# A change to a kernel

A Trainium2 kernel in raw Bass. Each change is traced through the code before it is run; then its result is given, and at the end why.

## The inputs

From the reference program:

~~~python
D_MODEL = 1024
BATCH = 1
SEQ = 512
DEPTH = 2
N_MIXERS = 2
N_RET_LAYERS = (DEPTH + 1) // 2
N_CONV_LAYERS = DEPTH // 2
RET_HEADS = 4
RET_DK = 256
RET_DV = 512
RET_QK = RET_HEADS * RET_DK
RET_V = RET_HEADS * RET_DV
RET_IN = 2 * RET_QK + 2 * RET_V
RET_CHUNK = 128
ROPE_BASE = 10000.0
CONV_WIDTH = 31
MOE_GROUPS = 4
MOE_EXPERTS_PER_GROUP = 8
MOE_EXPERTS = MOE_GROUPS * MOE_EXPERTS_PER_GROUP
MOE_TOPK = 2
MOE_FF = 512
MOE_BLOCK = 128
NORM_EPS = 1e-6
kernel_name = "hybrid_retention_conformer_hmoe"
_drawn_inputs = setup_inputs
def setup_inputs(seed: int = 0) -> dict:
    key = jax.random.key(seed)
    ks = iter(jax.random.split(key, 32))
    D = D_MODEL
    f32 = jnp.float32
    def nrm(shape, scale):
        return jax.random.normal(next(ks), shape, f32) * scale
    x = jax.random.normal(next(ks), (BATCH, SEQ, D), f32)
    offs = jax.random.randint(next(ks), (BATCH, 1), 0, 1024, dtype=jnp.int32)
    positions = (jnp.arange(SEQ, dtype=jnp.int32)[None, :] + offs).astype(jnp.int32)
    return {
        "x": x,
        "positions": positions,
        "norm_mix_g": 1.0 + nrm((DEPTH, D), 0.01),
        "norm_ffn_g": 1.0 + nrm((DEPTH, D), 0.01),
        "ret_w_in": nrm((N_RET_LAYERS, D, RET_IN), D ** -0.5),
        "ret_head_g": 1.0 + nrm((N_RET_LAYERS, RET_V), 0.01),
        "ret_w_out": nrm((N_RET_LAYERS, RET_V, D), RET_V ** -0.5),
        "conv_w_pw1": nrm((N_CONV_LAYERS, D, 2 * D), D ** -0.5),
        "conv_b_pw1": nrm((N_CONV_LAYERS, 2 * D), 0.01),
        "conv_w_dw": nrm((N_CONV_LAYERS, CONV_WIDTH, D), CONV_WIDTH ** -0.5),
        "conv_b_dw": nrm((N_CONV_LAYERS, D), 0.01),
        "conv_ln_g": 1.0 + nrm((N_CONV_LAYERS, D), 0.01),
        "conv_ln_b": nrm((N_CONV_LAYERS, D), 0.01),
        "conv_w_pw2": nrm((N_CONV_LAYERS, D, D), D ** -0.5),
        "conv_b_pw2": nrm((N_CONV_LAYERS, D), 0.01),
        "moe_w_rg": nrm((DEPTH, D, MOE_GROUPS), D ** -0.5),
        "moe_b_rg": nrm((DEPTH, MOE_GROUPS), 0.01),
        "moe_w_re": nrm((DEPTH, D, MOE_EXPERTS), D ** -0.5),
        "moe_b_re": nrm((DEPTH, MOE_EXPERTS), 0.01),
        "moe_w_gate": nrm((DEPTH, MOE_EXPERTS, D, MOE_FF), D ** -0.5),
        "moe_w_up": nrm((DEPTH, MOE_EXPERTS, D, MOE_FF), D ** -0.5),
        "moe_w_down": nrm((DEPTH, MOE_EXPERTS, MOE_FF, D), MOE_FF ** -0.5),
        "final_norm_g": 1.0 + nrm((D,), 0.01),
    }
def setup_inputs(seed=0):
    import zlib
    import numpy as np
    out = dict(_drawn_inputs(seed))
    spreads = {}
    factors = {'ret_head_g': 12.794,
     'conv_b_pw1': 3.908,
     'conv_b_dw': 3.539,
     'conv_ln_g': 33.315,
     'conv_ln_b': 32.31,
     'conv_b_pw2': 21.432,
     'moe_b_rg': 15.118,
     'final_norm_g': 32.057,
     'norm_ffn_g': 5.572,
     'moe_b_re': 4.593}
    for name, (base, spread) in spreads.items():
        noise = np.random.default_rng([zlib.crc32(name.encode()), seed]).standard_normal(out[name].shape)
        drawn = base * np.exp(spread * noise) if base else spread * noise
        out[name] = jnp.asarray(drawn.astype(out[name].dtype))
    for name, factor in factors.items():
        out[name] = (out[name] * factor).astype(out[name].dtype)
    return out
~~~

## The kernel

This version passes the check below. Parts that the changes do not touch are left out, as marked.

~~~python
from contextlib import ExitStack
import numpy as np
import concourse.bass as bass
from concourse import mybir
ALU = mybir.AluOpType
ACT = mybir.ActivationFunctionType
F32 = mybir.dt.float32
F32R = mybir.dt.float32r
I32 = mybir.dt.int32
U32 = mybir.dt.uint32
AX = mybir.AxisListType.X
P = 128
S = 512
D = 1024
NT = S // P
KT = D // P
HEADS, DK, DV = 4, 256, 512
QK, RV = HEADS * DK, HEADS * DV
WIDTH = 31
PAD = WIDTH - 1
NG, NPG = 4, 8
NE = NG * NPG
FF = 512
NL = 2
EPS = 1e-6
BLK = 32
QW = D // 4
GRP = 8
NBLK = 72
BIG = 1.0e6
FAR = 1.0e30
SLOT = 4096
NSLOT = 6
NWT = 4
TILES = 8
C_ID, C_TRI, C_ONE, C_IOTA, C_MOD = 0, 128, 256, 384, 456
C_INV, C_QOFF, C_REV4, C_REV32, C_A = 584, 585, 586, 590, 622
C_EYE, C_HALVES, NCONST = 630, 662, 698
G_MIX, G_FFN, G_HEAD, B_PW1, B_DW, LN_G, LN_B, W_DW = 0, 16, 32, 48, 64, 72, 80, 88
G_ROWS = W_DW + KT * WIDTH
NPAR = G_ROWS + NL * KT
DEPTH = 3
LOOPED = NE // DEPTH * DEPTH
ROUNDS = 2
HELD = (15, 13)
DIAGS = 16
TWO_PI = 6.283185307179586
PI = 3.1415925
ROUND = 12582912.0
TURN = (6.28125, 0.0019350051879882812, 3.0199159819567e-07)
class Link:
    def __init__(self, eng, sem):
        self.eng, self.sem, self.n = eng, sem, 0
    def sent(self, ins):
        ins.then_inc(self.sem, 1)
        self.n = self.n + 1
    def wait(self):
        self.eng.wait_ge(self.sem, self.n)
    def done(self, ins):
        self.sent(ins)
        self.wait()
def program(nc, x_in, pos_in, const_in, decay_in, par_in, w_qk, w_v, w_g, w_out, w_pw1, w_pw2, b_pw2,
            w_router, b_router, w_gu0, w_gu1, w_down, g_final, tok_in, out):
    with ExitStack() as ctx:
        def sb(name, shape, dt=F32):
            return ctx.enter_context(nc.sbuf_tensor(name, shape, dt))
        def sem(name):
            return ctx.enter_context(nc.semaphore(name))
        def sems(name, n):
            return [sem(f"{name}{i}") for i in range(n)]
        def next_tensor():
            return -(-nc.sbuf_base // 32) * 32
        ps = ctx.enter_context(nc.psum_tensor("ps", [P, 8, 512], F32))
# ... lines 74 to 87 left out
        par = sb("par", [P, NPAR])
# ... lines 89 to 106 left out
        def over(name, shape, under, words):
            return nc.alloc_sbuf_tensor_at(name, shape, F32R, offset=under + 4 * words)
        hT_hi = over("hT_hi", [P, KT, S], hT_at, 0)
        w_hi = over("w_hi", [P, NWT, 512], ring_at, 4 * SLOT)
        w_lo = over("w_lo", [P, NWT, 512], ring_at, 4 * SLOT + NWT * 512)
        hT_lo = over("hT_lo", [P, KT, S], ring_at, 5 * SLOT)
        oT_hi = over("oT_hi", [P, NT, S], area_a_at, 2048)
        oT_lo = over("oT_lo", [P, NT, S], area_c_at, 2048)
# ... lines 115 to 188 left out
        hThi_ready, hTlo_ready, oTlo_ready = sem("hThi_ready"), sem("hTlo_ready"), sem("oTlo_ready")
# ... lines 190 to 192 left out
        sc_mm, pv_mm, tr_mm = (sem(n) for n in ("sc_mm", "pv_mm", "tr_mm"))
        rot_ready, sT_ready, on_ready, x_added = (
            sem(n) for n in ("rot_ready", "sT_ready", "on_ready", "x_added"))
        v_ready, sg_ready, oroot_ready, oT_ready = (
            sem(n) for n in ("v_ready", "sg_ready", "oroot_ready", "oT_ready"))
# ... lines 198 to 205 left out
        def both(name):
            return sems(name, NL)
# ... lines 208 to 217 left out
        def expert_base(l, s):
            experts = len(range(s // 3, NE, DEPTH))
            return after_ret[s] + l * (16 * experts + in_conv[s])
        slots_of = [(0, 1, 2), (3, 4, 5), (6, 7, 8)]
        in_conv = [32, 32, 16, 16, 0, 0, 0, 0, 0]
        ret_tiles = HEADS * 4 * TILES
        pw1_tiles = 4 * TILES
        def diagonal(c, n):
            return diag[:, c, n, :] if n < DIAGS else diag_more[:, (n - DIAGS) * KT + c, :]
        def tile_column(output, k):
            return (k % 4) * D + (k // 4) * 512 if output else k * 512
# ... lines 229 to 231 left out
        def _(sp):
            def load_slot(s, w):
                sp.dma_start(places[s], w).then_inc(slot_loaded[s], 16)
# ... lines 235 to 258 left out
            def first_experts(l, tiles):
                sources = [(w_gu0, 0), (w_gu1, 0), (w_down, 0), (w_gu0, 1), (w_gu1, 1), (w_down, 1)]
                for s, (w, e) in enumerate(sources):
                    if s < 4:
                        sp.wait_ge(lo_ready, tiles[s])
                    elif s == 4:
                        sp.wait_ge(tile_used, NWT + tiles[4])
                    load_slot(s, w[l, e])
            first_experts(0, [ret_tiles - n * TILES for n in (3, 2, 1, 0, 0)])
            for l in range(NL):
# ... lines 269 to 301 left out
                if l == 0:
                    total = sp.value_load(cum[0:1, NE:NE + 1], min_val=NE, max_val=NBLK - 1)
                    last = sp.value_load(cum[0:1, NE - 1:NE], min_val=1, max_val=NBLK - 1)
                    for j in range(4):
                        if j == 2:
                            sp.wait_ge(y_mm[l], last)
                        else:
                            sp.wait_ge(gu_mm[l], last if j < 2 else total)
                        load_slot(j, w_pw1[j])
                if l == 0:
                    for n in range(2):
                        sp.wait_ge(lo_ready, ret_tiles + (n + 1) * TILES)
                        load_slot(n, w_pw2[n])
                    split = ret_tiles + pw1_tiles
                    sp.wait_ge(lo_ready, split)
                    load_slot(3, w_gu0[1, 1])
                    sp.wait_ge(conv_mm, ROUNDS)
                    load_slot(2, w_down[1, 0])
                    sp.wait_ge(hTlo_ready, 3 * KT)
                    load_slot(6, w_gu0[1, 2])
                    load_slot(7, w_gu1[1, 2])
                    sp.wait_ge(lo_ready, split + TILES)
                    load_slot(0, w_gu0[1, 0])
                    sp.wait_ge(lo_ready, split + 2 * TILES)
                    load_slot(1, w_gu1[1, 0])
                    sp.wait_ge(tile_used, NWT + split + 2 * TILES)
                    load_slot(4, w_gu1[1, 1])
                    load_slot(5, w_down[1, 1])
# ... lines 330 to 334 left out
        def _(pool):
            def split_lo(n, place, s, at):
                pool.wait_ge(hi_ready, n + 1)
                nc.gpsimd.tensor_tensor(w_lo[:, place, :], ring[:, s, at:at + 512],
                                        w_hi[:, place, :].bitcast(F32), ALU.subtract).then_inc(lo_ready, 1)
            with pool.Fori(0, HEADS) as h:
                for s in range(4):
# ... lines 342 to 360 left out
        def _(act):
            link = Link(act, act_link)
            def norm_roots(n, x_ready):
                for i in range(NT):
                    x_ready(i)
                    link.done(nc.scalar.activation(xn[:, i, :], x[:, i, :], ACT.Square, accum_out=ss[:, i:i + 1]))
                    nc.scalar.activation(rt[:, i:i + 1], ss[:, i:i + 1], ACT.Sqrt, bias=eps,
                                         scale=1.0 / D).then_inc(root_ready, 1)
            def split_hi(n, place, s, at):
                act.wait_ge(tile_used, n + 1)
                nc.scalar.copy(w_hi[:, place, :], ring[:, s, at:at + 512]).then_inc(hi_ready, 1)
            def norm_hi(n, m, gain, tiles=range(KT)):
                for k in tiles:
                    act.wait_ge(hT_mm, KT * n + k + 1)
                    nc.scalar.activation(hT_hi[:, k, :], ps[:, k, :], ACT.Copy,
                                         scale=par[:, gain + k:gain + k + 1]).then_inc(hThi_ready, 1)
            def first_half(added, count):
                for i in range(NT):
                    act.wait_ge(added, count + i + 1)
                    link.sent(nc.scalar.activation(area_a[:, i * 512:(i + 1) * 512], x[:, i, 0:512], ACT.Square,
                                                   accum_out=ss_first[:, i:i + 1]))
                link.wait()
                link.done(nc.scalar.activation(ss_bias, ss_first, ACT.Identity, bias=eps, scale=1.0 / D))
            def turned_x(n, added, count):
                def turned(k):
                    act.wait_ge(hT_mm, KT * n + k + 1)
                    nc.scalar.copy(hT[:, k, :], ps[:, k, :]).then_inc(hT_even, 1)
                def second_half(i):
                    act.wait_ge(added, count + i + 1)
                    link.sent(nc.scalar.activation(area_a[:, 2048 + i * 512:2048 + (i + 1) * 512], x[:, i, 512:D],
                                                   ACT.Square, accum_out=ss[:, i:i + 1]))
                def root(i):
                    nc.scalar.activation(rt[:, i:i + 1], ss[:, i:i + 1], ACT.Sqrt, bias=ss_bias[:, i:i + 1],
                                         scale=1.0 / D).then_inc(root_ready, 1)
# ... lines 395 to 407 left out
            def expert_norm(l):
                nc.scalar.activation(small[:, 40:41], small[:, 0:1], ACT.Exp)
                act.wait_ge(rstd_ready[l], 1)
                for i in range(NT):
                    nc.scalar.activation(xn[:, i, :], x[:, i, :], ACT.Copy, scale=rstd[:, i:i + 1]) \
                        .then_inc(xn_ready, 1)
            def expert_blocks(l):
# ... lines 415 to 424 left out
                with act.Fori(0, total) as t:
                    act.wait_ge(gu_mm[l], t + 1)
                    nc.scalar.activation(sg_e[:, :], ps[:, 2, 0:P], ACT.Silu).then_inc(silu_ready[l], 1)
                    act.wait_ge(y_mm[l], t + 1)
                    act.wait_ge(second_mm[l], t + 1)
                    nc.scalar.activation(y_hi[:, :], ps[:, 3, P:P + QW], ACT.Copy,
                                         scale=slots[:, bass.ds(t + NBLK, 1)]).then_inc(y_rounded[l], 1)
            act.dma_start(par[:, :], par_in).then_inc(par_loaded, 16)
            act.wait_ge(pad_zero, 1)
            nc.scalar.activation(small[:, 40:41], small[:, 0:1], ACT.Copy, scale=small[:, 1:2])
            act.wait_ge(par_loaded, 16)
            norm_hi(0, 0, G_MIX, range(0, 2))
            for h in range(HEADS):
                A, B = banks_of[h % 2]
                def split(s, first, last):
                    for k in range(first, last):
                        split_hi(4 * TILES * h + (s * TILES + k), k % NWT, s, tile_column(s == 3, k))
# ... lines 442 to 452 left out
                if h == 0:
# ... lines 454 to 458 left out
                    link.wait()
                    nc.scalar.activation(x_rt, x_ss, ACT.Sqrt, bias=eps, scale=1.0 / D).then_inc(x_root_ready, 1)
                split(0, NWT, TILES)
                if h == 0:
# ... lines 463 to 479 left out
                    nc.scalar.activation(sg[:, i, :], ps[:, A + i, :], ACT.Silu, scale=x_rstd[:, i:i + 1]) \
                        .then_inc(sg_ready, 1)
                for i in range(NT):
                    act.wait_ge(pv_mm, 4 * h + (i + 1))
                    nc.scalar.activation(squares[:, i, :], ps[:, B + i, :], ACT.Square,
                                         accum_out=ss[:, i:i + 1]).then_inc(act_head, 1)
                    act.wait_ge(act_head, 4 * h + (i + 1))
                    nc.scalar.activation(rt[:, i:i + 1], ss[:, i:i + 1], ACT.Sqrt, bias=x_eps[:, i:i + 1],
                                         scale=1.0 / DV).then_inc(oroot_ready, 1)
                for f in range(NT):
                    act.wait_ge(tr_mm, 4 * h + (f + 1))
                    nc.scalar.activation(oT_hi[:, f, :], ps[:, A + f, :], ACT.Copy,
                                         scale=par[:, 4 * h + G_HEAD + f:4 * h + G_HEAD + f + 1]).then_inc(oT_ready, 1)
                split(3, NWT, TILES)
            first_half(x_added, 8 * HEADS)
            turned_x(1, x_added, 8 * HEADS + 4)
            expert_norm(0)
            expert_blocks(0)
            def split_conv(first, last):
                for n in range(first, last):
                    if n % TILES == 0:
                        s = n // TILES % 4
                        act.wait_ge(slot_loaded[s], expert_base(1, s) - in_conv[s] + (16 if n < pw1_tiles else 32))
                    split_hi(ret_tiles + n, n % NWT, n // TILES % 4, tile_column(False, n % TILES))
            split_conv(0, 2)
            nc.scalar.activation(small[:, 40:41], small[:, 0:1], ACT.Sqrt)
            norm_roots(1, lambda i: act.wait_ge(combined, i + 1))
            norm_hi(2, 1, G_MIX + KT, range(0, KT // 2))
            split_conv(2, NWT)
            norm_hi(2, 1, G_MIX + KT, range(KT // 2, KT))
            split_conv(NWT, TILES)
            for j in range(4):
                split_conv((j + 1) * TILES, (j + 1) * TILES + NWT)
                act.wait_ge(tile_used, ret_tiles + (j + 1) * TILES + NWT)
                for c in (2 * j, 2 * j + 1):
                    if c >= 2:
                        act.wait_ge(u_ready, c - 1)
                    nc.scalar.activation(sig[:, c % 2, :], ps[:, 4 * (j % 2) + 2 + c % 2, :], ACT.Sigmoid,
                                         bias=par[:, B_PW1 + KT + c:B_PW1 + KT + c + 1]).then_inc(sig_ready, 1)
                if j < 3:
                    split_conv((j + 1) * TILES + NWT, (j + 2) * TILES)
            act.wait_ge(conv_mm, 1)
            for c in range(4):
                nc.scalar.activation(z[:, c, :], ps[:, c, :], ACT.Identity,
                                     bias=par[:, B_DW + c:B_DW + c + 1]).then_inc(z_ready, 1)
            act.wait_ge(half_mm, 1)
            nc.scalar.copy(sums, ps[:, 0, :]).then_inc(half_ready, 1)
            act.wait_ge(shift_mm, 1)
            nc.scalar.activation(shift, ps[:, 1, :], ACT.Copy, scale=-2.0 / (BLK * D)).then_inc(shift_ready, 1)
            for c in range(4):
                act.wait_ge(shifted, c + 1)
                nc.scalar.activation(z_squares[:, c, :], z[:, c, :], ACT.Square).then_inc(squared, 1)
            act.wait_ge(conv_mm, 2)
            for c in (4, 5):
                nc.scalar.activation(z[:, c, :], ps[:, c, :], ACT.Identity,
                                     bias=par[:, B_DW + c:B_DW + c + 1]).then_inc(z_ready, 1)
            for c in (4, 5):
                act.wait_ge(z_ready, c + 1)
                nc.scalar.activation(z_squares[:, c, :], z[:, c, :], ACT.Square).then_inc(squared, 1)
            nc.scalar.activation(small[:, 40:41], small[:, 0:1], ACT.Sqrt)
            act.wait_ge(var_ready, 1)
            nc.scalar.activation(ln_root, ln_var, ACT.Sqrt, bias=eps).then_inc(lnroot_ready, 1)
            act.wait_ge(mean_mm, 1)
            nc.scalar.activation(mean.rearrange("p (g s) -> p g s", g=4), ps[:, 4:8, 0:P], ACT.Copy,
                                 scale=1.0 / BLK).then_inc(mean_ready, 1)
            for k in range(KT):
                act.wait_ge(zn_ready, k + 1)
                nc.scalar.activation(z[:, k, :], z[:, k, :], ACT.Silu, bias=par[:, LN_B + k:LN_B + k + 1],
                                     scale=par[:, LN_G + k:LN_G + k + 1]).then_inc(zh_ready, 1)
                act.wait_ge(zh_ready, k + 1)
                nc.scalar.copy(hT_hi[:, k, :], z[:, k, :]).then_inc(hThi_ready, 1)
            split_conv(pw1_tiles + NWT, pw1_tiles + 2 * TILES)
            nc.scalar.activation(small[:, 40:41], small[:, 0:1], ACT.Sqrt)
            first_half(x2_added, 0)
            turned_x(3, x2_added, NT)
            expert_norm(1)
            expert_blocks(1)
            nc.scalar.activation(small[:, 40:41], small[:, 0:1], ACT.Sqrt)
            norm_roots(3, lambda i: act.wait_ge(combined, NT + i + 1))
        @block.tensor
        def _(pe):
            def turn_norm(n):
                for i in range(NT):
                    pe.wait_ge(xn_ready, 4 * (n - 1) + i + 1)
                    for k in range(KT):
                        last = nc.tensor.transpose(ps[:, k, i * P:(i + 1) * P], xn[:, i, k * P:(k + 1) * P], ident)
                        if i == NT - 1:
                            last.then_inc(hT_mm, 1)
            def turn_x(added, count):
                for k in range(KT):
                    for i in range(NT):
                        if k == 0:
                            pe.wait_ge(added, count - NT)
                        elif k == KT // 2:
                            pe.wait_ge(added, count - NT + i + 1)
                        last = nc.tensor.transpose(ps[:, k, i * P:(i + 1) * P], x[:, i, k * P:(k + 1) * P], ident)
                    last.then_inc(hT_mm, 1)
            def stay_awake(bank, times):
                for _ in range(times):
                    nc.tensor.matmul(ps[:, bank, :], ident, const[:, 0:512], start=True, stop=True)
            def three(at, lhs, rhs, start, stop):
                nc.tensor.matmul(at, lhs[0], rhs[0], start=start, stop=False)
                nc.tensor.matmul(at, lhs[0], rhs[1], start=False, stop=False)
                return nc.tensor.matmul(at, lhs[1], rhs[0], start=False, stop=stop)
            def product(number, bank, weights_stand, operand=None, begin=True, last=True, tiles=range(TILES),
                        split=None, turned=None, done=None):
                tokens = operand or (hT_hi, hT_lo)
                for k in tiles:
                    w = (w_hi[:, k % NWT, :], w_lo[:, k % NWT, :])
                    pe.wait_ge(lo_ready, number(k) + 1)
                    if split is not None:
                        pe.wait_ge(hThi_ready, split[0] + k + 1)
                        pe.wait_ge(hTlo_ready, split[0] + k + 1)
                    if turned is not None:
                        pe.wait_ge(oT_ready, turned + (k + 1))
                        pe.wait_ge(oTlo_ready, turned + (k + 1))
                    row = k % 4 if operand else k
                    for m in range(4):
                        if split is not None and k == tiles[0] and 0 < m < split[1]:
                            pe.wait_ge(hTlo_ready, split[0] + m + 1)
                        cols = slice(m * P, (m + 1) * P)
                        start, stop = begin and k == tiles[0], last and k == tiles[-1]
                        if weights_stand:
                            ins = three(ps[:, bank + m, :], [t[:, cols] for t in w], [t[:, row, :] for t in tokens],
                                        start, stop)
                        else:
                            ins = three(ps[:, bank + m, :], [t[:, row, cols] for t in tokens], w, start, stop)
                        if done is not None and k == tiles[-1] and m < 3:
                            ins.then_inc(done, 1)
                    ins.then_inc(tile_used, 1)
            def pick_rows(l, t):
                pe.wait_ge(rows_known[l], t + 1)
                if not (isinstance(t, int) and t == 0):
                    pe.wait_ge(staged[l], t)
                for i in range(NT):
                    for g in range(4):
                        last = nc.tensor.matmul(ps[32 * g:32 * g + 32, 0, 0:QW], block_rows[:, i, :],
                                                xn[:, i, g * QW:(g + 1) * QW],
                                                start=(i == 0), stop=(i == NT - 1), tile_position=(0, 32 * g))
                last.then_inc(pick_mm[l], 1)
            def route(l):
                for k in range(KT):
                    pe.wait_ge(hT_odd if k % 2 else hT_even, 4 * l + k // 2 + 1)
                    at = 64 * (k % 2)
                    last = nc.tensor.matmul(ps[at:at + NG + NE, 0, :], wr[:, l, k, :], hT[:, k, :],
                                            start=(k < 2), stop=(k >= KT - 2), tile_position=(0, at))
                last.then_inc(logitT_mm[l], 1)
                pe.wait_ge(logitT_ready[l], 1)
                for i in range(NT):
                    last = nc.tensor.matmul(ps[:, 1, i * 64:i * 64 + NG + NE], logitsT[:, i * P:(i + 1) * P],
                                            const[0:64 + NG + NE, C_HALVES:C_HALVES + NG + NE], start=True, stop=True)
                last.then_inc(logit_mm[l], 1)
                stay_awake(4, 6)
                pe.wait_ge(onehot_ready[l], 1)
                nc.tensor.matmul(ps[:, 5, 0:9 * NE], counting[:, 0, :], onehot_r[:, :], start=True, stop=False)
                for j in range(8):
                    last = nc.tensor.matmul(
                        ps[:, 5, (j + 1) * NE:9 * NE].rearrange("p (r e) -> p r e", e=NE), counting[:, 1, :],
                        onehot_r[:, j * NE:(j + 1) * NE].unsqueeze(1).to_broadcast([P, 8 - j, NE]),
                        start=False, stop=(j == 7))
                last.then_inc(rank_mm[l], 1)
                stay_awake(4, 4)
                for i in range(NT):
                    pe.wait_ge(xn_ready, 4 * (2 * l) + i + 1)
                pick_rows(l, 0)
                pe.wait_ge(slots_spread[l], 1)
                for j in range(8):
                    pe.wait_ge(spread_ready[l], j + 1)
                    last = nc.tensor.matmul(ps[:, 1, 0:3 * NBLK].rearrange("p (q b) -> p q b", q=3), slot_hot_r[:, j, :],
                                            block_hot_r[:, :, j, :], start=(j == 0), stop=(j == 7))
                last.then_inc(idx_mm[l], 1)
            def put_rows(half, bank, done):
                for i in range(2):
                    cols = slice((2 * half + i) * P, (2 * half + i + 1) * P)
                    for n, part in enumerate((y_hi, y_lo)):
                        for g in range(4):
                            rows = slice(32 * g, 32 * g + 32)
                            last = nc.tensor.matmul(ps[:, bank + g, i * QW:(i + 1) * QW], slot_tok[rows, cols],
                                                    part[rows, :], start=(i == 0 and n == 0), stop=(i == 1 and n == 1),
                                                    tile_position=(32 * g, 0))
                last.then_inc(done, 1)
# ... lines 661 to 689 left out
            def experts(l):
                with pe.Fori(0, LOOPED // DEPTH) as turn:
                    for n in range(DEPTH):
                        slots = slots_of[n]
                        if n == 0:
                            first = pe.value_load(cum[0:1, bass.ds(DEPTH * turn, 1)], min_val=0, max_val=NBLK - 2)
                        else:
                            first = after
                        after = pe.value_load(cum[0:1, bass.ds(DEPTH * turn + (n + 1), 1)], min_val=1, max_val=NBLK - 1)
                        with pe.Fori(first, after) as t:
                            one_block(l, t, turn, *slots)
                for e in range(LOOPED, NE):
                    first = pe.value_load(cum[0:1, e:e + 1], min_val=0, max_val=NBLK - 2)
                    after = pe.value_load(cum[0:1, e + 1:e + 2], min_val=1, max_val=NBLK - 1)
                    with pe.Fori(first, after) as t:
                        one_block(l, t, e // DEPTH, *slots_of[e % DEPTH])
                total = pe.value_load(cum[0:1, NE:NE + 1], min_val=NE, max_val=NBLK - 1)
                pe.wait_ge(y_split[l], total + 1)
                pe.wait_ge(tok_hot[l], total + 1)
                pe.wait_ge(added[l], 4 * total + 4)
                put_rows(0, 0, first_mm[l])
                stay_awake(4, 2)
                put_rows(1, 4, second_mm[l])
            pe.sem_inc(tile_used, NWT)
            pe.wait_ge(const_loaded, 16)
            for i in range(NT):
                pe.wait_ge(x_loaded[i], 16)
                for k in range(KT):
                    last = nc.tensor.transpose(ps[:, k, i * P:(i + 1) * P], x[:, i, k * P:(k + 1) * P], ident)
                    if i == NT - 1:
                        last.then_inc(hT_mm, 1)
            pe.wait_ge(hTlo_ready, 1)
            stay_awake(0, 3)
            with pe.Fori(0, HEADS // 2) as pair:
                for odd in range(2):
                    h, A, B = 2 * pair + odd, *banks_of[odd]
                    def tile(s):
                        return lambda k: 4 * TILES * h + (s * TILES + k)
# ... lines 728 to 748 left out
                        if i == 0:
                            pe.wait_ge(sg_ready, 4 * h + 4)
                        for f in range(NT):
                            last = nc.tensor.transpose(ps[:, A + f, i * P:(i + 1) * P], sg[:, i, f * P:(f + 1) * P],
                                                       ident)
                            if i == NT - 1:
                                last.then_inc(tr_mm, 1)
                    for n, at in enumerate((B, A)):
                        if n:
                            pe.wait_ge(oTlo_ready, 4 * h + 4)
                        product(tile(3), at, False, operand=(oT_hi, oT_lo), tiles=range(4 * n, 4 * n + 4),
                                turned=(4 * h if n == 0 else None))
            turn_x(x_added, 8 * HEADS + 8)
            route(0)
            experts(0)
            pe.wait_ge(combined, 2)
            stay_awake(0, 1)
            pe.wait_ge(combined, NT)
            turn_norm(2)
            for j in range(4):
                if j >= 2:
                    pe.wait_ge(u_ready, 2 * j - 2)
                product(lambda k: ret_tiles + j * TILES + k, 4 * (j % 2), True, split=(KT, 4))
            def sum_channels(bank, tiles, first, begin, end):
                for g in range(4):
                    last = nc.tensor.matmul(ps[32 * g:32 * g + 32, bank, :], ones[:, 0:BLK], tiles[:, first + g, :],
                                            start=begin, stop=end, tile_position=(0, 32 * g))
                return last
            def sum_quarters(bank, tiles, channels, begin, end):
                for c in channels:
                    for g in range(4):
                        last = nc.tensor.matmul(ps[32 * g:32 * g + 32, bank, 0:P], ones[:, 0:BLK],
                                                tiles[:, c, g * P:(g + 1) * P], start=begin and c == channels[0],
                                                stop=end and c == channels[-1], tile_position=(0, 32 * g))
                return last
            def spread_quarters(at, part):
                for g in range(4):
                    rows = slice(32 * g, 32 * g + 32)
                    last = nc.tensor.matmul(ps[:, 4 + g, at:at + P], ones[rows, :], part[rows, :], start=True,
                                            stop=True, tile_position=(32 * g, 0))
                return last
            def square(r, c):
                return slice(32 * r, 32 * r + 32), slice(32 * c, 32 * c + 32)
            for m in range(ROUNDS):
                pe.wait_ge(u_ready, (6, 8)[m])
                for n in range(WIDTH - HELD[m]):
# ... lines 795 to 800 left out
                    if n == 0 or n == DIAGS:
                        pe.wait_ge(diag_ready, KT if n == 0 else KT + 4)
                    for c in range(4):
                        for r in range(4):
# ... lines 805 to 827 left out
            pe.wait_ge(zv_ready, 2)
            sum_quarters(0, z, range(4, KT), False, True).then_inc(sums_mm, 1)
            pe.wait_ge(squared, 6)
            pe.wait_ge(squared_v, 2)
            sum_quarters(2, z_squares, range(4, KT), False, True).then_inc(sums_mm, 1)
            pe.wait_ge(mean_known, 1)
            spread_quarters(0, ln_mean).then_inc(mean_mm, 1)
            stay_awake(1, 1)
            pe.wait_ge(mean_ready, 1)
            pe.wait_ge(scale_known, 1)
            spread_quarters(P, ln_scale).then_inc(scale_mm, 1)
            pe.wait_ge(u_ready, KT)
            stay_awake(1, 2)
            for n in range(2):
                product(lambda k: ret_tiles + pw1_tiles + n * TILES + k, 4 * n, False, split=(2 * KT, 0),
                        done=pw2_mm)
            turn_x(x2_added, 2 * NT)
            route(1)
            experts(1)
        @block.vector
        def _(dve):
            link = Link(dve, dve_link)
            V = nc.vector
            def scale_norm(n, tiles=range(NT)):
                for i in tiles:
                    dve.wait_ge(root_ready, 4 * (n - 1) + i + 1)
                    link.done(V.reciprocal(rstd[:, i:i + 1], rt[:, i:i + 1]))
                    if n < 4:
                        V.tensor_scalar(xn[:, i, :], x[:, i, :], rstd[:, i:i + 1], None, ALU.mult) \
                            .then_inc(xn_ready, 1)
                    else:
                        V.scalar_tensor_tensor(out=xn[:, i, :], in0=x[:, i, :], scalar=rstd[:, i:i + 1],
                                               in1=gfin[:, :], op0=ALU.mult, op1=ALU.mult).then_inc(xn_ready, 1)
            def turned_x(n):
                for k in range(1, KT, 2):
                    dve.wait_ge(hT_mm, KT * n + k + 1)
                    V.tensor_copy(hT[:, k, :], ps[:, k, :]).then_inc(hT_odd, 1)
            def expert_norm(l, n):
                dve.wait_ge(root_ready, 4 * (n - 1) + NT)
                V.reciprocal(rstd[:, :], rt[:, :]).then_inc(rstd_ready[l], 1)
            def norm_lo(n, m, gain, tiles=range(KT)):
                for k in tiles:
                    dve.wait_ge(hThi_ready, KT * m + k + 1)
                    V.scalar_tensor_tensor(out=hT_lo[:, k, :], in0=ps[:, k, :], scalar=par[:, gain + k:gain + k + 1],
                                           in1=hT_hi[:, k, :].bitcast(F32), op0=ALU.mult, op1=ALU.subtract) \
                        .then_inc(hTlo_ready, 1)
            def first_max(l, scores, best, rev, n, oh, ready=None):
                shape = [P, NT, n]
                link.done(V.tensor_tensor(eq[:, :, 0:n], scores, best.unsqueeze(2).to_broadcast(shape), ALU.is_equal))
                link.done(V.tensor_tensor(eq[:, :, 0:n], eq[:, :, 0:n], rev.unsqueeze(1).to_broadcast(shape), ALU.mult))
                link.done(V.tensor_reduce(pick[:, :], eq[:, :, 0:n], AX, ALU.max))
                ins = V.tensor_tensor(oh, eq[:, :, 0:n], pick[:, :].unsqueeze(2).to_broadcast(shape), ALU.is_equal)
                if ready is None:
                    link.done(ins)
                else:
                    ins.then_inc(ready, 1)
            def know_rows(l, t):
                first = isinstance(t, int) and t == 0
# ... lines 886 to 896 left out
            def stage(l, t):
                if not (isinstance(t, int) and t == 0):
                    dve.wait_ge(hgT_ready[l], t)
                dve.wait_ge(pick_mm[l], t + 1)
                V.transpose(hg[:, :, :].rearrange("p k s -> p (k s)"), ps[:, 0, 0:QW]).then_inc(staged[l], 1)
            def turned_block(l, t):
                dve.wait_ge(staged[l], t + 1)
                V.tensor_tensor(hgT[:, :, :], hg[:, :, :],
                                par[:, G_ROWS + KT * l:G_ROWS + KT * (l + 1)].unsqueeze(2).to_broadcast([P, KT, BLK]),
                                ALU.mult).then_inc(hgT_ready[l], 1)
            def route(l):
# ... lines 908 to 938 left out
                link.done(V.tensor_reduce(second[:, :], le[:, :, :], AX, ALU.max))
                V.tensor_tensor(expert_exp, second[:, :], best[:, :], ALU.subtract).then_inc(exp_arg[l], 1)
                first_max(l, le[:, :, :], second[:, :], rev, NE, oh_r[:, NT:2 * NT, :], onehot_ready[l])
                dve.wait_ge(exp_ready[l], 2)
# ... lines 943 to 999 left out
            def add_tile(i, bank):
                return V.tensor_tensor(x[:, i, :].rearrange("p (g c) -> p g c", g=4),
                                       x[:, i, :].rearrange("p (g c) -> p g c", g=4),
                                       ps[:, bank:bank + 4, i % 2 * QW:(i % 2 + 1) * QW], ALU.add)
            def expert_blocks(l, n):
                total = dve.value_load(cum[0:1, NE:NE + 1], min_val=NE, max_val=NBLK - 1)
                with dve.Fori(0, total) as t:
# ... lines 1007 to 1020 left out
                    V.scalar_tensor_tensor(out=y_lo[:, :], in0=ps[:, 3, P:P + QW],
                                           scalar=slots[:, bass.ds(t + NBLK, 1)], in1=y_hi[:, :].bitcast(F32),
                                           op0=ALU.mult, op1=ALU.subtract).then_inc(y_split[l], 1)
                if l == 1:
                    dve.wait_ge(gfin_loaded, 16)
                for i in range(NT):
                    if i % 2 == 0:
                        dve.wait_ge(second_mm[l] if i else first_mm[l], total + 1)
                    dve.wait_ge(added[l], 4 * total + (i + 1))
                    add_tile(i, 4 if i > 1 else 0).then_inc(combined, 1)
                    if i > 1:
                        scale_norm(n, [i - 2])
# ... lines 1033 to 1066 left out
            with dve.Fori(0, HEADS // 2) as pair:
                for odd in range(2):
                    h, A, B = 2 * pair + odd, *banks_of[odd]
                    for n, dst in enumerate((qT, kT)):
# ... lines 1071 to 1079 left out
                        dve.wait_ge(dve_head, 2 * h + (n + 1))
                        V.tensor_tensor(dst[:, 0, :], tmp[:, 0, :], tmp[:, 1, :], ALU.subtract).then_inc(rot_ready, 1)
                        V.tensor_tensor(dst[:, 1, :], tmp[:, 2, :], tmp[:, 3, :], ALU.add).then_inc(rot_ready, 1)
                    for j in range(NT):
                        dve.wait_ge(sc_mm, 4 * h + (j + 1))
                        V.tensor_tensor(sT[:, j, j * P:S], ps[:, B + j, 0:S - j * P],
                                        decay[:, bass.ds(h, 1), 0:S - j * P].rearrange("p a s -> p (a s)"),
                                        ALU.mult).then_inc(sT_ready, 1)
                    for i in range(NT):
                        dve.wait_ge(oroot_ready, 4 * h + (i + 1))
                        V.reciprocal(rstd[:, i:i + 1], rt[:, i:i + 1]).then_inc(dve_norm, 1)
                        dve.wait_ge(dve_norm, 4 * h + (i + 1))
                        dve.wait_ge(sg_ready, 4 * h + (i + 1))
                        V.scalar_tensor_tensor(out=sg[:, i, :], in0=ps[:, B + i, :], scalar=rstd[:, i:i + 1],
                                               in1=sg[:, i, :], op0=ALU.mult, op1=ALU.mult).then_inc(on_ready, 1)
                    for f in range(NT):
                        dve.wait_ge(oT_ready, 4 * h + (f + 1))
                        V.scalar_tensor_tensor(out=oT_lo[:, f, :], in0=ps[:, A + f, :],
                                               scalar=par[:, bass.ds(4 * h + (G_HEAD + f), 1)],
                                               in1=oT_hi[:, f, :].bitcast(F32), op0=ALU.mult, op1=ALU.subtract) \
                            .then_inc(oTlo_ready, 1)
                    for m in range(8):
                        i, n = m % 4, m // 4
                        if i == 0:
                            dve.wait_ge(tile_used, 4 * TILES * h + (3 * TILES + 4 * (n + 1) + NWT))
                        V.tensor_tensor(x[:, i, n * 512:(n + 1) * 512], x[:, i, n * 512:(n + 1) * 512], ps[:, (A if n else B) + i, :],
                                        ALU.add).then_inc(x_added, 1)
            dve.wait_ge(x_added, 8 * HEADS + 8)
            turned_x(1)
# ... lines 1109 to 1123 left out
            def glu(j):
                for c in (2 * j, 2 * j + 1):
                    dve.wait_ge(sig_ready, c + 1)
                    V.scalar_tensor_tensor(out=uT[:, c, PAD:PAD + S], in0=ps[:, 4 * (j % 2) + c % 2, :],
                                           scalar=par[:, B_PW1 + c:B_PW1 + c + 1], in1=sig[:, c % 2, :],
                                           op0=ALU.add, op1=ALU.mult).then_inc(u_ready, 1)
# ... lines 1130 to 1171 left out
            dve.wait_ge(sums_mm, 1)
            V.tensor_scalar(ln_mean, ps[:, 0, 0:P], 1.0 / D, None, ALU.mult).then_inc(mean_known, 1)
            dve.wait_ge(mean_known, 1)
            link.done(V.tensor_tensor(ln_var, ln_mean, ln_mean, ALU.mult))
            dve.wait_ge(sums_mm, 2)
            V.scalar_tensor_tensor(out=ln_var, in0=ps[:, 2, 0:P], scalar=1.0 / D, in1=ln_var, op0=ALU.mult,
                                   op1=ALU.subtract).then_inc(var_ready, 1)
            def centre(c):
                V.tensor_tensor(z[:, c, :], z[:, c, :], mean, ALU.subtract).then_inc(centred, 1)
            def scale_z(c):
                dve.wait_ge(centred, c + 1)
                V.scalar_tensor_tensor(out=z[:, c, :].rearrange("p (g s) -> p g s", g=4), in0=ps[:, 4:8, P:2 * P],
                                       scalar=1.0 / BLK, in1=z[:, c, :].rearrange("p (g s) -> p g s", g=4),
                                       op0=ALU.mult, op1=ALU.mult).then_inc(zn_ready, 1)
            dve.wait_ge(lnroot_ready, 1)
            V.reciprocal(ln_scale, ln_root).then_inc(scale_known, 1)
            dve.wait_ge(mean_ready, 1)
            centre(0)
            centre(1)
            dve.wait_ge(scale_mm, 1)
            scale_z(0)
            centre(2)
            scale_z(1)
            for k in range(KT):
                if k + 3 < KT:
                    centre(k + 3)
                dve.wait_ge(hThi_ready, 2 * KT + k + 1)
                V.tensor_tensor(hT_lo[:, k, :], z[:, k, :], hT_hi[:, k, :].bitcast(F32), ALU.subtract) \
                    .then_inc(hTlo_ready, 1)
                if k + 2 < KT:
                    scale_z(k + 2)
            for n in range(2):
                for i in range(NT):
                    if i < 3:
                        dve.wait_ge(pw2_mm, 3 * n + i + 1)
                    else:
                        dve.wait_ge(tile_used, NWT + ret_tiles + pw1_tiles + (n + 1) * TILES)
                    V.tensor_tensor(x[:, i, n * 512:(n + 1) * 512], x[:, i, n * 512:(n + 1) * 512],
                                    ps[:, 4 * n + i, :], ALU.add).then_inc(x2_added, 1)
# ... lines 1211 to 1213 left out
_NAMES = ("x_in", "pos_in", "const_in", "decay_in", "par_in", "w_qk", "w_v", "w_g", "w_out", "w_pw1", "w_pw2", "b_pw2",
# ... lines 1215 to 1237 left out
def kernel(**inputs):
# ... lines 1239 to 1242 left out
    def strips(w):
        return w.reshape(NL, 4, KT, BLK).transpose(1, 3, 0, 2).reshape(P, NL * KT)
    def columns(w):
        return w.reshape(-1, P).T
    def crossed(w):
        return w.reshape(2, 4, 4, BLK, -1).transpose(0, 2, 1, 3, 4).reshape(D, -1)
    taps = a["conv_w_dw"][0].reshape(WIDTH, KT, P).transpose(2, 1, 0).reshape(P, KT * WIDTH)
    par = np.concatenate([columns(a["norm_mix_g"]), columns(a["norm_ffn_g"]), columns(a["ret_head_g"]),
                          columns(a["conv_b_pw1"]), columns(crossed(a["conv_b_dw"])),
                          columns(crossed(a["conv_ln_g"])), columns(crossed(a["conv_ln_b"])), taps,
                          strips(a["norm_ffn_g"])], axis=1)
    w_in = a["ret_w_in"][0]
    def slots(w):
        n = w.shape[1]
        return w.reshape(KT, P, n, 512).transpose(2, 1, 0, 3).reshape(n, P, SLOT)
    def tiled(w):
        rows, cols = w.shape[2:]
        return w.reshape(NL, NG, NPG, 4, rows // P, BLK, cols).transpose(0, 2, 1, 3, 5, 4, 6).reshape(NL, NE, P, SLOT)
# ... lines 1261 to 1277 left out
    aps = [nc.dram_tensor(n, arrays[n].shape, mybir.dt.from_np(arrays[n].dtype), kind="ExternalInput").ap()
           for n in _NAMES]
    out = nc.dram_tensor("out", (S, D), F32, kind="ExternalOutput").ap()
# ... lines 1281 to 1284 left out
~~~

## The check

Each version is built for the chip and then run in the instruction-level simulator with its race detector on. The run must end, and the outputs must be finite and agree with the reference within bounds. A version can fail by a data race, a semaphore race, a deadlock, NaN or inf, wrong values, a read of memory that it has not written, or a refusal by the build. The simulator fills memory that was never written with NaN and refuses most reads of bytes that still belong to an earlier tile.

## Change 1, to the kernel above

~~~diff
--- before.py
+++ after.py
@@ -44,6 +44,8 @@
 ROUNDS = 2
 HELD = (15, 13)
 DIAGS = 16
+SCALED = ((0, slice(0, S // 2)), (0, slice(S // 2, S))) + tuple((k, slice(0, S)) for k in range(1, KT))
+TURNED = ((0, slice(0, S // 2)), (0, slice(S // 2, S)), (1, slice(0, S)), (2, slice(0, S)), (3, slice(0, S)))
 TWO_PI = 6.283185307179586
 PI = 3.1415925
 ROUND = 12582912.0
@@ -317,7 +319,7 @@
                     load_slot(3, w_gu0[1, 1])
                     sp.wait_ge(conv_mm, ROUNDS)
                     load_slot(2, w_down[1, 0])
-                    sp.wait_ge(hTlo_ready, 3 * KT)
+                    sp.wait_ge(hTlo_ready, 3 * KT + 1)
                     load_slot(6, w_gu0[1, 2])
                     load_slot(7, w_gu1[1, 2])
                     sp.wait_ge(lo_ready, split + TILES)
@@ -486,9 +488,9 @@
                     act.wait_ge(act_head, 4 * h + (i + 1))
                     nc.scalar.activation(rt[:, i:i + 1], ss[:, i:i + 1], ACT.Sqrt, bias=x_eps[:, i:i + 1],
                                          scale=1.0 / DV).then_inc(oroot_ready, 1)
-                for f in range(NT):
+                for f, cols in TURNED:
                     act.wait_ge(tr_mm, 4 * h + (f + 1))
-                    nc.scalar.activation(oT_hi[:, f, :], ps[:, A + f, :], ACT.Copy,
+                    nc.scalar.activation(oT_hi[:, f, cols], ps[:, A + f, cols], ACT.Copy,
                                          scale=par[:, 4 * h + G_HEAD + f:4 * h + G_HEAD + f + 1]).then_inc(oT_ready, 1)
                 split(3, NWT, TILES)
             first_half(x_added, 8 * HEADS)
@@ -542,12 +544,12 @@
             act.wait_ge(mean_mm, 1)
             nc.scalar.activation(mean.rearrange("p (g s) -> p g s", g=4), ps[:, 4:8, 0:P], ACT.Copy,
                                  scale=1.0 / BLK).then_inc(mean_ready, 1)
-            for k in range(KT):
-                act.wait_ge(zn_ready, k + 1)
-                nc.scalar.activation(z[:, k, :], z[:, k, :], ACT.Silu, bias=par[:, LN_B + k:LN_B + k + 1],
+            for n, (k, cols) in enumerate(SCALED):
+                act.wait_ge(zn_ready, n + 1)
+                nc.scalar.activation(z[:, k, cols], z[:, k, cols], ACT.Silu, bias=par[:, LN_B + k:LN_B + k + 1],
                                      scale=par[:, LN_G + k:LN_G + k + 1]).then_inc(zh_ready, 1)
-                act.wait_ge(zh_ready, k + 1)
-                nc.scalar.copy(hT_hi[:, k, :], z[:, k, :]).then_inc(hThi_ready, 1)
+                act.wait_ge(zh_ready, n + 1)
+                nc.scalar.copy(hT_hi[:, k, cols], z[:, k, cols]).then_inc(hThi_ready, 1)
             split_conv(pw1_tiles + NWT, pw1_tiles + 2 * TILES)
             nc.scalar.activation(small[:, 40:41], small[:, 0:1], ACT.Sqrt)
             first_half(x2_added, 0)
@@ -582,19 +584,28 @@
                 nc.tensor.matmul(at, lhs[0], rhs[1], start=False, stop=False)
                 return nc.tensor.matmul(at, lhs[1], rhs[0], start=False, stop=stop)
             def product(number, bank, weights_stand, operand=None, begin=True, last=True, tiles=range(TILES),
-                        split=None, turned=None, done=None):
+                        split=None, turned=None, halves=None, done=None):
                 tokens = operand or (hT_hi, hT_lo)
                 for k in tiles:
                     w = (w_hi[:, k % NWT, :], w_lo[:, k % NWT, :])
                     pe.wait_ge(lo_ready, number(k) + 1)
+                    if halves is not None:
+                        ready = 1 if k == 0 else k + 2
+                        pe.wait_ge(hThi_ready, halves + ready)
+                        pe.wait_ge(hTlo_ready, halves + ready)
                     if split is not None:
                         pe.wait_ge(hThi_ready, split[0] + k + 1)
                         pe.wait_ge(hTlo_ready, split[0] + k + 1)
                     if turned is not None:
-                        pe.wait_ge(oT_ready, turned + (k + 1))
-                        pe.wait_ge(oTlo_ready, turned + (k + 1))
+                        ready = 1 if k == 0 else k + 2
+                        pe.wait_ge(oT_ready, turned + ready)
+                        pe.wait_ge(oTlo_ready, turned + ready)
                     row = k % 4 if operand else k
                     for m in range(4):
+                        if turned is not None and k == 0 and m == 2:
+                            pe.wait_ge(oTlo_ready, turned + 2)
+                        if halves is not None and k == 0 and m == 2:
+                            pe.wait_ge(hTlo_ready, halves + 2)
                         if split is not None and k == tiles[0] and 0 < m < split[1]:
                             pe.wait_ge(hTlo_ready, split[0] + m + 1)
                         cols = slice(m * P, (m + 1) * P)
@@ -755,9 +766,9 @@
                                 last.then_inc(tr_mm, 1)
                     for n, at in enumerate((B, A)):
                         if n:
-                            pe.wait_ge(oTlo_ready, 4 * h + 4)
+                            pe.wait_ge(oTlo_ready, 5 * h + 5)
                         product(tile(3), at, False, operand=(oT_hi, oT_lo), tiles=range(4 * n, 4 * n + 4),
-                                turned=(4 * h if n == 0 else None))
+                                turned=(5 * h if n == 0 else None))
             turn_x(x_added, 8 * HEADS + 8)
             route(0)
             experts(0)
@@ -839,7 +850,7 @@
             pe.wait_ge(u_ready, KT)
             stay_awake(1, 2)
             for n in range(2):
-                product(lambda k: ret_tiles + pw1_tiles + n * TILES + k, 4 * n, False, split=(2 * KT, 0),
+                product(lambda k: ret_tiles + pw1_tiles + n * TILES + k, 4 * n, False, halves=2 * KT,
                         done=pw2_mm)
             turn_x(x2_added, 2 * NT)
             route(1)
@@ -1092,11 +1103,11 @@
                         dve.wait_ge(sg_ready, 4 * h + (i + 1))
                         V.scalar_tensor_tensor(out=sg[:, i, :], in0=ps[:, B + i, :], scalar=rstd[:, i:i + 1],
                                                in1=sg[:, i, :], op0=ALU.mult, op1=ALU.mult).then_inc(on_ready, 1)
-                    for f in range(NT):
-                        dve.wait_ge(oT_ready, 4 * h + (f + 1))
-                        V.scalar_tensor_tensor(out=oT_lo[:, f, :], in0=ps[:, A + f, :],
+                    for n, (f, cols) in enumerate(TURNED):
+                        dve.wait_ge(oT_ready, 5 * h + (n + 1))
+                        V.scalar_tensor_tensor(out=oT_lo[:, f, cols], in0=ps[:, A + f, cols],
                                                scalar=par[:, bass.ds(4 * h + (G_HEAD + f), 1)],
-                                               in1=oT_hi[:, f, :].bitcast(F32), op0=ALU.mult, op1=ALU.subtract) \
+                                               in1=oT_hi[:, f, cols].bitcast(F32), op0=ALU.mult, op1=ALU.subtract) \
                             .then_inc(oTlo_ready, 1)
                     for m in range(8):
                         i, n = m % 4, m // 4
@@ -1178,26 +1189,33 @@
                                    op1=ALU.subtract).then_inc(var_ready, 1)
             def centre(c):
                 V.tensor_tensor(z[:, c, :], z[:, c, :], mean, ALU.subtract).then_inc(centred, 1)
-            def scale_z(c):
+            def scale_z(c, cols=slice(0, S)):
                 dve.wait_ge(centred, c + 1)
-                V.scalar_tensor_tensor(out=z[:, c, :].rearrange("p (g s) -> p g s", g=4), in0=ps[:, 4:8, P:2 * P],
-                                       scalar=1.0 / BLK, in1=z[:, c, :].rearrange("p (g s) -> p g s", g=4),
-                                       op0=ALU.mult, op1=ALU.mult).then_inc(zn_ready, 1)
+                at = z[:, c, cols].rearrange("p (g s) -> p g s", s=P)
+                V.scalar_tensor_tensor(out=at, in0=ps[:, 4 + cols.start // P:4 + cols.stop // P, P:2 * P],
+                                       scalar=1.0 / BLK, in1=at, op0=ALU.mult, op1=ALU.mult).then_inc(zn_ready, 1)
+            def lower(n):
+                k, cols = SCALED[n]
+                dve.wait_ge(hThi_ready, 2 * KT + n + 1)
+                V.tensor_tensor(hT_lo[:, k, cols], z[:, k, cols], hT_hi[:, k, cols].bitcast(F32), ALU.subtract) \
+                    .then_inc(hTlo_ready, 1)
             dve.wait_ge(lnroot_ready, 1)
             V.reciprocal(ln_scale, ln_root).then_inc(scale_known, 1)
             dve.wait_ge(mean_ready, 1)
             centre(0)
             centre(1)
             dve.wait_ge(scale_mm, 1)
-            scale_z(0)
+            scale_z(0, slice(0, S // 2))
+            scale_z(0, slice(S // 2, S))
             centre(2)
             scale_z(1)
+            lower(0)
+            lower(1)
             for k in range(KT):
                 if k + 3 < KT:
                     centre(k + 3)
-                dve.wait_ge(hThi_ready, 2 * KT + k + 1)
-                V.tensor_tensor(hT_lo[:, k, :], z[:, k, :], hT_hi[:, k, :].bitcast(F32), ALU.subtract) \
-                    .then_inc(hTlo_ready, 1)
+                if k:
+                    lower(k + 1)
                 if k + 2 < KT:
                     scale_z(k + 2)
             for n in range(2):
~~~

### Trace

1. The hunks, in order.
- Constants: SCALED has 9 entries (tile 0 in two 256-column halves, then tiles 1 to 7). TURNED has 5 entries (tile 0 in halves, then 1, 2, 3).
- SP: the wait before slots 6 and 7 becomes `3 * KT + 1` on hTlo_ready.
- ACT, heads: oT_hi is written per TURNED entry from `ps[:, A + f, cols]`, with oT_ready 5 per head.
- ACT, conv: Silu on z and the copy to hT_hi follow SCALED; zn_ready, zh_ready and hThi_ready count 9.
- PE, `product`: new parameter `halves`, changed `turned` counts, extra waits at m = 2.
- PE, heads: 4h becomes 5h.
- PE, pw2: `halves=2 * KT` replaces `split`.
- DVE, heads: oT_lo follows TURNED.
- DVE, conv: `scale_z` takes columns; `lower(n)` writes hT_lo by SCALED entry.

2. Are the conv counts complete? DVE issues scale_z(0, first half), scale_z(0, second half), scale_z(1), then scale_z(2) to scale_z(7) for k = 0 to 5. That gives 2 + 1 + 6 = 9 increments of zn_ready. ACT waits n + 1 for n = 0 to 8, so entry 2 (tile 1) needs 3, which scale_z(1) supplies. `lower` runs for 0, 1, then k + 1 for k = 1 to 7, which is 2 to 8: nine increments of hTlo_ready. Each of the nine has its own ACT counterpart.

3. Can DVE and ACT block one another here? lower(0) needs hThi_ready 2·8+1 = 17; ACT raises it after zn 1, issued before it. lower(1) needs 18, after zn 2. At k = 1, lower(2) needs 19, after zn 3, already issued. At k = 4, lower(5) needs 22, so zn 6; scale_z(4) is the sixth issue and ran at k = 2. At k = 7, lower(8) needs 25, so zn 9; scale_z(7) ran at k = 5. No cycle arises.

4. Does `scale_z` address the right bytes? For the first half, `4 + 0 // 128 : 4 + 256 // 128` is banks 4:6, shape [128, 2, 128], and `at` is z columns 0:256 as [128, 2, 128]. The second half is banks 6:8. The default gives 4:8 and g = 4. There is one PSUM tensor input, and the output is SBUF, legal for VectorE. `dve.wait_ge(centred, c + 1)` covers both halves of tile 0, since centre(0) is the first increment. z is read by `lower` only after the hT_hi copy, which followed `act.wait_ge(zh_ready, n + 1)`.

5. Does pw2 read finished data? k = 0 waits for 16+1 = 17 on both semaphores, enough for columns 0:256, used by m = 0 and m = 1. At m = 2 hTlo_ready 18 is awaited, and lower(1) itself waited for hThi_ready 18, so hT_hi columns 256:512 are also complete. For k = 1, ready = 3 gives 19, and k = 7 gives 25. The second product finds all of these met. Its outputs go to banks 4 to 7, where scale_z last read before lower(8); PE passed 25 in the first product, so those reads are over. The first product uses banks 0 to 3, and DVE's last reads of banks 0 and 2 (ln_mean, ln_var) precede its hT_lo work through var_ready and lnroot_ready.

6. Is the SP threshold right? hTlo_ready stood at 16 before pw2 by norms 0 and 2, the base the old 3·KT also assumed; plus 9 is 25 = 3·8+1. Slots 6 and 7 are therefore loaded after the last `lower`, as the old line did after the last tile. Later printed users of hTlo_ready do not appear.

7. Are the head counts consistent? ACT and DVE each send 5 per head. DVE waits 5h + n + 1. PE uses turned = 5h: k = 0 needs 1, then 2 on oTlo_ready at m = 2, and k = 1, 2, 3 need 3, 4, 5. For h = 3 the last is 20, equal to 4 heads × 5. For n = 1 the wait is 5h + 5. All four readers of the old multiple 4h on these semaphores are changed in the diff. The scale column `4 * h + G_HEAD + f` properly keeps 4h, as it indexes par.

8. May head h + 1 overwrite oT_hi while PE reads head h? ACT waits for tr_mm 4(h+1) + 1, and those transposes follow the head's products on PE, whose matmuls complete in program order by the Trainium skill (TensorE page). The reuse is closed by `act.wait_ge(tr_mm, 4 * h + (f + 1))`.

9. Do the halves of tile 0 keep engines off one PSUM bank? Take h = 0, banks A to A+3. ACT issues entry 0, reading `ps[:, A, 0:256]` on all 128 partitions, which raises oT_ready to 1. ACT's next instruction is entry 1, reading `ps[:, A, 256:512]`; its only wait is tr_mm 1, already met. On oT_ready 1, DVE passes `dve.wait_ge(oT_ready, 5 * h + (n + 1))` with n = 0 and reads `ps[:, A, 0:256]`. A bank is 512 fp32 columns, so both halves sit in bank A, in all four quadrants. Nothing makes ACT's entry 1 wait for DVE's entry 0, and DVE's entry 0 does not wait for oT_ready 2.

10. Did the old code have this pair? There ACT read the whole of bank A + f, then went to bank A + f + 1 while DVE read bank A + f. The banks differed each time. The split brings ACT and DVE onto one bank at once. The Trainium skill (PSUM page) states that ScalarE and VectorE reads of one bank × quadrant at once raise `PSUM_COLLISION`, reads against reads and disjoint columns included. Both bytes are only read, so no value is overwritten; the conflict is at the bank.

11. Does anything else separate them? link.wait is not used in this loop, and oT_ready is the only semaphore between the two. ACT entry 1 starts right behind entry 0 on its queue, the moment that releases DVE. The overlap is therefore likely in every head. From entry 2 on, ACT is in bank A + 1; DVE entry 1 waits for oT_ready 2, so later pairs use different banks.

12. Does the conv half repeat it? In the `SCALED` loop ACT works from z in SBUF and DVE alone reads banks 4 to 7, so no.

13. Weighing: counts, columns and reuse close in steps 2 to 8. What remains is the unordered ACT and DVE read of bank A in step 9, first met in head 0. Whether a read against a read is reported by the check is the uncertain part; by the stated bank rule it is a conflict. The forecast is a PSUM bank conflict; otherwise a pass.

Verdict before the run: it fails with a data race (chance of passing: 48 in 100).

### Result

The version failed with a data race.

~~~text
PsumBankConflict: PSUM bank conflict (core 0): DVE READ(ps) and the earlier Activation READ(ps) both use PSUM bank 0, partitions 0-31, and nothing orders them: the earlier instruction is Activation instruction #62 and engine DVE is only synchronized with Activation instructions through #61.
Prior Instruction I-858 : ACT Activation wait:S[tr_mm]>=1 out=[dt.float32r@oT_hi_53_set+256:[[2048, 128], [1, 256]]] in=[dt.float32@ps_set+256:[[4096, 128], [1, 256]], 0, dt.float32@par_set+32:[[352, 128], [1, 1]], 0] func=ActivationFunctionType.Copy  update:S[oT_ready]++1
Current Instruction I-6231 : DVE TensorScalarPtr out=[dt.float32r@oT_lo_54_set:[[2048, 128], [1, 256]]] in=[dt.float32@ps_set:[[4096, 128], [1, 256]], dt.float32@par_set:R[DVE_tmp_6236][[352, 128], [1, 1]], dt.float32@oT_hi_53_set:[[2048, 128], [1, 256]]] op0=AluOpType.mult reverse0=False op1=AluOpType.subtract reverse1=False apply_transpose=False is_tensor_scalar_addr=False is_scalar_tensor_tensor=True is_tensor_tensor_scan=False negate_second_output=False  update:S[oTlo_ready]++1
~~~

## Trying a fix

Step 9 found this: Activation instruction #62 reads `ps_set+256`, columns 256:512 of bank 0, and DVE, synchronized only through #61, reads columns 0:256 of that bank. The repair can order the second half after DVE's first; waiting on ACT hands PE the first half earliest.

~~~diff
--- before.py
+++ after.py
@@ -491,4 +491,6 @@
                 for f, cols in TURNED:
                     act.wait_ge(tr_mm, 4 * h + (f + 1))
+                    if cols.start:
+                        act.wait_ge(oTlo_ready, 5 * h + 1)
                     nc.scalar.activation(oT_hi[:, f, cols], ps[:, A + f, cols], ACT.Copy,
                                          scale=par[:, 4 * h + G_HEAD + f:4 * h + G_HEAD + f + 1]).then_inc(oT_ready, 1)
~~~

Only the second half of tile 0 has a nonzero `cols.start`. ACT then reads it after DVE's first read of bank A has completed, and DVE's second read already waits for `oT_ready` 5h + 2. The new wait cannot close a cycle, since DVE's first entry needs only `oT_ready` 5h + 1, sent by ACT before it. Later entries use different banks. The remaining risk is a later fault, likely in left-out lines or in the conv half, that this first stop hid. Chance of passing: 88 in 100.

The patched version passed the check.

The run confirms that waiting for `oTlo_ready` 5h + 1 orders the reads of bank A; the patched version was not run on a chip. The patch cures the fault and keeps both splits. It gives up the overlap of ACT's second piece with DVE's first. Raising DVE's first wait to `oT_ready` 5h + 2 is another place for the mend, which was not run. That the wait on ACT "hands PE the first half earliest" was not timed.

## Why change 1 failed

The Trainium skill (PSUM page) gives the rule: ScalarE and VectorE may not access one bank × quadrant at once, even as two reads of disjoint columns. Before the change one ACT read covered a whole bank, so DVE was released to it as ACT moved to the next. The fault would likely be met on a chip too (not run): the page measured colliding reads mostly returning wrong data, and nothing prevents overlap here.

The trace in hindsight. The real cause was reached. Steps 9 to 11 decided it and hold. The counts hold too: nine increments each of `zn_ready`, `hThi_ready` and `hTlo_ready`, 16 + 9 = 25 for SP, and 5 × 4 = 20 for the heads. The failing run settles the doubt in step 13: the check does report a read against a read. The patched version keeps the `SCALED` and `TURNED` halves and passes, which agrees with steps 2 to 8 and 12 in the simulator. The base of 16 on `hTlo_ready` in step 6 rests on `norm_lo` calls in left-out lines, supported by the old `3 * KT`; the step that found the fault rests on printed lines.

To carry over. When a PSUM read shared by ACT and DVE is split into column pieces with a semaphore increment per piece, check that the engine that reads first either takes its next piece from another bank × quadrant than the one the other engine has just been released to read, or is ordered against that read; disjoint columns and read-only access do not help.
